# A change to a kernel

A Trainium2 kernel in raw Bass. Each change is traced through the code before it is run; then its result is given, and at the end why.

## The inputs

From the reference program:

~~~python
D_MODEL = 1024
BATCH = 1
SEQ = 256
DEPTH = 1
MEM_LEN = 256
HEAD_DIM = 128
ATTN_HEADS = 6
ATTN_KV_HEADS = 2
ATTN_GROUP = ATTN_HEADS // ATTN_KV_HEADS
WINDOW = 128
BLOCK = 128
ROPE_DIM = HEAD_DIM // 4
ROPE_THETA = 500000.0
LRU_WIDTH = 768
LRU_BLOCKS = 6
LRU_BLOCK_W = LRU_WIDTH // LRU_BLOCKS
CONV_WIDTH = 4
CONV_LEFT = CONV_WIDTH // 2
LRU_C = 8.0
MEM_HEADS = 4
N_BRANCH = 3
PEER_HEADS = 8
PEER_KEYS = 128
PEER_EXPERTS = PEER_KEYS * PEER_KEYS
PEER_QDIM = 256
PEER_HALF = PEER_QDIM // 2
PEER_TOPK = 16
PEER_CHUNK = 128
EPS = 1e-6
NEG_INF = -1e30
ATTN_Q_W = ATTN_HEADS * HEAD_DIM
ATTN_KV_W = ATTN_KV_HEADS * HEAD_DIM
MEM_Q_W = MEM_HEADS * HEAD_DIM
GATE_W = N_BRANCH * D_MODEL
IN_W = ATTN_Q_W + 2 * ATTN_KV_W + 2 * LRU_WIDTH + MEM_Q_W + GATE_W
DEPTH_2 = 2
MIX_WIDTH = 512
N_BRANCH_2 = 4
RET_HEADS = 4
RET_DK = MIX_WIDTH // RET_HEADS
RET_DV = MIX_WIDTH // RET_HEADS
RET_CHUNK = 128
ROPE_BASE = 10000.0
CONV_CH = MIX_WIDTH
CONV_WIDTH_2 = 31
SWA_HEADS = 8
def setup_inputs(seed=0):
    out = dict(first_inputs(seed))
    for name, value in second_inputs(seed + 1).items():
        if name != "x":
            out[name + "_2"] = value
    return out
def setup_inputs(seed=0):
    import zlib
    import numpy as np
    out = dict(_drawn_inputs(seed))
    spreads = {}
    factors = {'attn_sink': 8.0, 'lru_br': 2.734, 'swa_sinks_2': 2.986, 'g_mem': 2.724, 'lru_bi': 2.96}
    for name, (base, spread) in spreads.items():
        noise = np.random.default_rng([zlib.crc32(name.encode()), seed]).standard_normal(out[name].shape)
        drawn = base * np.exp(spread * noise) if base else spread * noise
        out[name] = __import__('jax').numpy.asarray(drawn.astype(out[name].dtype))
    for name, factor in factors.items():
        out[name] = (out[name] * factor).astype(out[name].dtype)
    return out
~~~

## The kernel

This version passes the check below. Parts that the changes do not touch are left out, as marked.

~~~python
import numpy as np
import concourse.bass as bass
from concourse import mybir
ALU = mybir.AluOpType
ACT = mybir.ActivationFunctionType
AXIS_X = mybir.AxisListType.X
F32 = mybir.dt.float32
F32R = mybir.dt.float32r
U32 = mybir.dt.uint32
I32 = mybir.dt.int32
P = 128
TOKENS, D = 256, 1024
TILES = TOKENS // P
KD = D // P
# ... lines 15 to 21 left out
ROPE_DIM, ROPE_THETA = 32, 500000.0
WINDOW = 128
PEER_HEADS, KEYS, TOPK = 8, 128, 16
# ... lines 25 to 34 left out
BRANCH_ORDER = (0, 1, 3, 2)
# ... lines 36 to 74 left out
def shape_constants():
# ... lines 76 to 80 left out
    half = ROPE_DIM // 2
# ... lines 82 to 117 left out
LAYER_CONSTS = ("ret_cos", "ret_sin", "swap2", "decay", "tril", "half_ones")
BIAS_CONSTS = ("bucket", "outside")
def pack(c, names):
    return np.concatenate([c[n] for n in names], axis=1)
# ... lines 122 to 131 stand in the diff
    def __init__(self, hi, lo):
        self.hi, self.lo = hi, lo
    def at(self, f):
        return Pair(f(self.hi), f(self.lo))
class Rounds:
    def __init__(self, k):
        self.k, self.unit, self.stages = k, 0, set()
    def reached(self, key, i):
        return self.unit > self.k.place_of[key, i]
    def run(self, main, sides):
        sides = list(sides)
        for _ in main:
            for s in list(sides):
                if next(s, "end") == "end":
                    sides.remove(s)
        for s in sides:
            for _ in s:
                pass
# ... lines 150 to 152 left out
def pipeline(generators, distance=2):
    waiting, live, rounds = list(generators), [], 0
    while waiting or live:
        if waiting and rounds % distance == 0:
# ... lines 157 to 164 left out
        self.e, self.sem, self.count = engine, k.sem(name), 0
    def then(self, instruction):
        self.count += 1
        instruction.then_inc(self.sem, 1)
        self.e.wait_ge(self.sem, self.count)
class Kernel:
    def __init__(self, nc, dram, out):
        self.nc, self.dram, self.out = nc, dram, out
        self.sems, self.names, self.address = {}, 0, {}
        self.top = (nc.sbuf_base + 63) // 64 * 64
        self.end = nc.sbuf_usable_end
        self.bank = [nc.alloc_psum_tensor(f"stream_bank{i}", [P, 512], F32) for i in range(STREAM_BANKS)]
        self.bank += [nc.alloc_psum_tensor(f"side_bank{i}", [P, 512], F32) for i in range(5)]
        self.free = [self.sem(f"bank_free{i}") for i in range(8)]
        self.uses, self.over, self.bank_of = [0] * 8, {}, {}
# ... lines 180 to 182 left out
        self.tiles()
    def sem(self, name):
        if name not in self.sems:
            self.sems[name] = self.nc.alloc_semaphore(name)
# ... lines 187 to 199 stand in the diff
    def width(self, n):
        return self.plan[n][1].shape[-1]
    def place(self, name, shape, dtype=F32, at=None):
        size = 4 * int(np.prod(shape[1:]))
        size = (size + 31) // 32 * 32
        if at is None:
            at = self.top
            self.top += size
        assert at + size <= self.end, (name, at + size - self.end)
        self.names += 1
        t = self.nc.alloc_sbuf_tensor_at(f"{name}_{self.names}", list(shape), dtype, offset=at)
        self.address[t.name] = at
        return t
    def addr(self, t):
        return self.address[t.name]
    def pair(self, name, shape, at=None):
# ... lines 216 to 232 left out
        self.cols = self.place("cols", [P, COLS_N])
        self.base = base = self.place("base_consts", [P, 2 * P + 1])
        self.ident, self.iota, self.inv_freq = base[:, 0:P], base[:, P:2 * P], base[:, 2 * P:2 * P + 1]
# ... lines 236 to 238 left out
        self.X = self.place("X", [P, TILES, D])
# ... lines 240 to 247 left out
    def mixer_tiles(self, phase):
        self.top = phase
# ... lines 250 to 261 left out
        self.gates = self.place("gates", [P, 24, TOKENS])
        at = self.addr(self.gates)
# ... lines 264 to 277 left out
        self.ang, self.kk = (self.place(n, [P, TOKENS], at=self.addr(self.lru_i) + 1024 * i)
                             for i, n in enumerate(("ang", "kk")))
        self.rope_tmp = self.place("rope_tmp", [P, TOKENS])
        self.x_res = self.place("x_res", [P, TILES, D], at=self.addr(self.qk))
    def peer_tiles(self, phase):
# ... lines 283 to 318 stand in the diff
        widths = {"ret_cos": TOKENS, "ret_sin": TOKENS, "swap2": P, "decay": RET_HEADS * TOKENS, "tril": P, "half_ones": P}
        at, c = 0, {}
        for n in LAYER_CONSTS:
            c[n] = self.lc[:, at:at + widths[n]]
# ... lines 323 to 326 left out
        self.bias = self.place("bias", [P, SWA_HEADS, 2 * P])
# ... lines 328 to 355 left out
        at = self.addr(self.gates2)
# ... lines 357 to 361 left out
STATS = {n: i + 1 for i, n in enumerate(("nm", "nx", "nf", "nl", "n1.0", "n2.0", "n1.1", "n2.1"))}
# ... lines 363 to 366 left out
class Head:
    def __init__(self, k, kind, h, layer=0):
        self.kind, self.h = kind, h
        if kind == "swa":
            self.place = place = h
            c, half = divmod(h, 2)
# ... lines 373 to 414 left out
def pe_program(k):
    nc, pe = k.nc, k.nc.tensor
    mm, U, at = nc.tensor.matmul, k.place_of, Rounds(k)
    unit_mm, tm_mm = k.sem("unit_mm"), k.sem("tm_mm")
    rotation, turn, tm_count = [0, 1, 2], [0], [0]
    k.mm_done = {}
    def take(b, label):
        if k.uses[b]:
            pe.wait_ge(k.free[b], k.uses[b])
        k.uses[b] += 1
        k.over[label] = (k.free[b], k.uses[b])
        k.bank_of[label] = b
        return k.bank[b]
    def mm3(out, l, r, start, stop):
        mm(out, l.hi, r.hi, start=start, stop=False)
        mm(out, l.hi, r.lo, start=False, stop=False)
        return mm(out, l.lo, r.hi, start=False, stop=stop)
# ... lines 432 to 435 left out
    def fm_unit(key, i, rhs, chunks, outs=1, ready=None):
        n = U[key, i]
        w = unit(n)
        bank = take(rotation[turn[0] % len(rotation)], (key, i))
        turn[0] += 1
        for j in range(outs):
            for c in range(chunks):
                if ready is not None:
                    pe.wait_ge(*ready(c))
                a = (j * chunks + c) * P
                last = mm3(bank[:, j * TOKENS:(j + 1) * TOKENS], w.at(lambda t: t[:, a:a + P]),
                           rhs.at(lambda t: t[:, c, :]), c == 0, c == chunks - 1)
        last.then_inc(unit_mm, 1)
        at.unit = n + 1
    def tm_unit(key, i, lhs, first, chunks, width, banks, start, stop, ready=None):
# ... lines 451 to 469 left out
        at.unit = n + 1
    def keep_warm(name):
        bank = take(SIDE + 4, ("warm", name))
        for _ in range(KEEP_WARM):
# ... lines 474 to 495 left out
        bank = take(SIDE + s.place % 2, ("score", s.number))
        for sem, count in ready:
            pe.wait_ge(sem, count)
        for (t, k0, kn), (a, _) in zip(s.segments, s.where):
# ... lines 500 to 505 left out
        bank = take(SIDE + 2, ("turn", s.number))
        pe.wait_ge(k.sem("normed"), s.number + 1)
        for (t, k0, kn), (a, _) in zip(s.segments, s.where):
# ... lines 509 to 513 left out
        bank = take(SIDE + 3, ("head", s.number))
# ... lines 515 to 524 left out
        for half in range(2):
# ... lines 526 to 528 left out
    def mixer():
# ... lines 530 to 532 left out
        for _ in norm_turns(k.m_in, "nm"):
# ... lines 534 to 573 left out
        def rope():
            for c in ROPE_ORDER:
# ... lines 576 to 581 left out
                mm(bank[:, 0:TOKENS], k.swap1, k.qk[:, c, :], start=True, stop=True).then_inc(k.sem("rope_mm"), 1)
# ... lines 583 to 594 left out
        def main():
# ... lines 596 to 611 left out
            for key, n, first, chunks in SPANS:
# ... lines 613 to 618 left out
                part = k.branch.at(lambda t: t[:, first:first + chunks, :])
# ... lines 620 to 625 left out
    def peer():
        keep_warm("nf")
        for _ in norm_turns(k.X, "nf"):
# ... lines 629 to 673 stand in the diff
            pe.wait_ge(k.sem("expert_lo"), j + 1)
            one = ep.at(lambda x: x[:, :].unsqueeze(1))
            tm_unit("peer_v", j, one, 0, 1, 1024, banks, j == 0, j == KEYS - 1)
        keep_warm("nl")
    def layer(l):
        name = lambda s: f"{s}.{l}"
        keep_warm(name("n1"))
        for _ in norm_turns(k.X, name("n1")):
# ... lines 682 to 762 left out
        def retention_head(h):
# ... lines 764 to 770 left out
            scores = k.S2[h % 2]
# ... lines 772 to 867 left out
        for _ in norm_turns(k.X, name("n2")):
# ... lines 869 to 882 left out
def act_program(k):
    nc, act = k.nc, k.nc.scalar
    activation, U, at = nc.scalar.activation, k.place_of, Rounds(k)
    unit_mm, own = k.sem("unit_mm"), Own(k, act, "act_own")
# ... lines 887 to 894 left out
    def advance(key, i):
        n = U[key, i]
        hi(n + AHEAD)
        at.unit = n + 1
        return n
    def evict(key, i, dst, func=ACT.Copy, **kw):
        n = advance(key, i)
        b = k.bank_of[key, i]
        act.wait_ge(unit_mm, n + 1)
        activation(dst, k.bank[b][:, 0:TOKENS], func, **kw).then_inc(k.free[b], 1)
# ... lines 905 to 912 left out
        for (t, h), (sem, count) in ready:
# ... lines 914 to 916 left out
        last.then_inc(k.sem("norm_squares"), 1)
        act.wait_ge(k.sem("norm_sums"), STATS[name])
        activation(r, r, ACT.Sqrt, scale=1.0 / D).then_inc(k.sem("norm_roots"), 1)
# ... lines 920 to 928 left out
    def split_hi(dst, src, sem, scale=1.0):
        activation(dst, src, ACT.Copy, scale=scale).then_inc(k.sem(sem), 1)
# ... lines 931 to 935 left out
        src, scale = (k.bank[b], s.scale) if s.bias is None else (s.S, 1.0)
# ... lines 937 to 960 left out
    def mixer():
# ... lines 962 to 964 left out
        memory = norm_hi("nm", "g_mem", k.memT)
# ... lines 966 to 968 left out
        for _ in memory:
# ... lines 970 to 991 left out
        def lru_gates(i):
            j, bank = i % LRU_BATCH, k.bank[SIDE + 4]
            for kind in range(2):
# ... lines 995 to 1001 left out
                for d in range(2):
                    last = activation(dst[:, j, d, :], bank[:, d * TOKENS:(d + 1) * TOKENS], ACT.Tanh, scale=0.5,
                                      bias=hb[:, kind * 12 + d * 6 + i:kind * 12 + d * 6 + i + 1])
# ... lines 1005 to 1040 left out
        def attention():
            while not at.reached("qm", MEM_HEADS - 1) or "rope_tables" not in at.stages:
                yield
            act.wait_ge(unit_mm, U["vm", 3] + 1)
# ... lines 1045 to 1093 left out
    def peer():
        act.wait_ge(*k.over["w_out", 1, 1])
        norm_stats("nf", k.X, [((t, h), k.over["w_out", h, t]) for h in range(2) for t in range(TILES)], k.squares2)
        for _ in norm_hi("nf", "g_ffn", k.h2T):
# ... lines 1098 to 1147 stand in the diff
                expert_hi(j + 2)
            advance("peer_v", j)
        norm_stats("nl", k.X, [((t, h), k.over["peer_v", t, h]) for t in range(TILES) for h in range(2)], k.squares2)
    def layer(l):
        name = lambda s: f"{s}.{l}"
        pieces = [(t, h) for t in range(TILES) for h in range(2)]
        if l == 0:
            ready = [(th, (k.sem("x_final"), i + 1)) for i, th in enumerate(pieces)]
# ... lines 1156 to 1158 left out
        for _ in norm_hi(name("n1"), name("norm1"), k.hT2):
# ... lines 1160 to 1165 left out
        def convolution():
# ... lines 1167 to 1185 left out
            for i in range(KM):
                act.wait_ge(k.sem("conv_normed"), KM * l + i + 1)
                own.then(activation(k.cv[:, i, :], k.cv[:, i, :], ACT.Silu, scale=k.col(name("cln_g"), i),
                                    bias=k.col(name("cln_b"), i)))
# ... lines 1190 to 1327 left out
        for _ in norm_hi(name("n2"), name("norm2"), k.hT2):
# ... lines 1329 to 1345 left out
def dve_program(k):
    nc, dve, V = k.nc, k.nc.vector, k.nc.vector
    U, at, own = k.place_of, Rounds(k), Own(k, dve, "dve_own")
    unit_mm, unit_hi, unit_lo = k.sem("unit_mm"), k.sem("unit_hi"), k.sem("unit_lo_dve")
# ... lines 1350 to 1357 left out
    def advance(key, i):
        n = U[key, i]
        lo(n + AHEAD)
        at.unit = n + 1
        return n
    def norm_sums(name):
        sq, r = k.small(name + "_sq", 2 * TILES), k.small(name + "_r", TILES)
        dve.wait_ge(k.sem("norm_squares"), STATS[name])
# ... lines 1366 to 1390 left out
        bank, label, n = k.bank[SIDE + s.place % 2], ("score", s.number), len(s.where)
# ... lines 1392 to 1423 left out
        for half in range(2):
# ... lines 1425 to 1448 left out
    def mixer():
# ... lines 1450 to 1452 left out
        memory = norm_lo("nm", "g_mem", k.memT)
# ... lines 1454 to 1456 left out
        for _ in memory:
# ... lines 1458 to 1538 left out
        def lru():
            yield from tables()
            for i in range(LRU_BLOCKS):
# ... lines 1542 to 1546 left out
                sums = k.bank[SIDE + 4][:, i % 2 * TOKENS:(i % 2 + 1) * TOKENS]
# ... lines 1548 to 1565 left out
            def add(i):
                c = ROPE_ORDER[i]
                dve.wait_ge(k.sem("rope_mul"), i + 1)
                V.tensor_tensor(k.qk[:, c, :], k.qk[:, c, :], turned(i), ALU.add).then_inc(k.free[SIDE + 2 + i % 2], 1)
# ... lines 1570 to 1590 left out
        def main():
# ... lines 1592 to 1606 left out
            for place, (key, n, first, chunks) in enumerate(SPANS):
                while key not in at.stages:
                    yield
                if place == 0:
                    dve.wait_ge(*k.over["gate", 23])
                outs = 2 if chunks == 4 else 1
                for i in range(KD // outs):
                    advance(key, i)
                    gate = k.gates[:, n * KD + i * outs:n * KD + (i + 1) * outs, :]
# ... lines 1616 to 1619 left out
                    else:
                        dve.wait_ge(unit_mm, U[key, i] + 1)
                        own.then(V.scalar_tensor_tensor(product, gate[:, 0, :], 1.0, product, ALU.add, ALU.mult))
                        V.tensor_tensor(total, total, product, ALU.add).then_inc(k.free[b], 1)
# ... lines 1624 to 1630 left out
    def top16(src, values, places):
        own.then(V.max(values[:, 0:8], src))
        own.then(V.max_index(places[:, 0:8], values[:, 0:8], src))
        own.then(V.match_replace(src, values[:, 0:8], src, -3.0e38))
        own.then(V.max(values[:, 8:16], src))
        own.then(V.max_index(places[:, 8:16], values[:, 8:16], src))
    def peer():
        norm_diag("nf")
        for _ in norm_lo("nf", "g_ffn", k.h2T):
# ... lines 1640 to 1727 stand in the diff
        for t in range(TILES):
            for h in range(2):
                cols = slice(h * 512, (h + 1) * 512)
                V.scalar_tensor_tensor(k.X[:, t, cols], k.X[:, t, cols], r[:, t:t + 1], k.g_final[:, cols], ALU.mult,
                                       ALU.mult).then_inc(k.sem("x_final"), 1)
    def layer(l):
        name = lambda s: f"{s}.{l}"
        norm_diag(name("n1"))
        for _ in norm_lo(name("n1"), name("norm1"), k.hT2):
# ... lines 1737 to 1757 left out
        def convolution():
            bank, mean, var = k.bank[SIDE + 4], k.t2[:, 0, :], k.t2[:, 1, :]
            for i in range(KM):
# ... lines 1761 to 1763 left out
                sums = bank[:, i % 2 * TOKENS:(i % 2 + 1) * TOKENS]
# ... lines 1765 to 1770 left out
                V.scalar_tensor_tensor(k.cv[:, i, :], k.cu[:, i, j:j + TOKENS], w(j), sums, ALU.mult, ALU.add).then_inc(
# ... lines 1772 to 1784 left out
            V.tensor_scalar(var, bank[:, TOKENS:2 * TOKENS], 1.0 / MIX, EPS, ALU.mult, ALU.add).then_inc(k.free[SIDE + 4], 1)
# ... lines 1786 to 1791 left out
            for i in range(KM):
# ... lines 1793 to 1795 left out
                V.tensor_tensor(k.ys.lo[:, 4 + i, :], u, k.ys.hi[:, 4 + i, :], ALU.subtract).then_inc(k.sem("conv_lo"), 1)
# ... lines 1797 to 1828 left out
            def add(c):
                dve.wait_ge(k.sem("rot_mul"), 8 * l + c + 1)
                V.tensor_tensor(k.rqk[:, c, :], k.rqk[:, c, :], turned(c), ALU.add).then_inc(k.free[SIDE + 2 + (c + 1) % 2], 1)
# ... lines 1832 to 1918 left out
        def main():
# ... lines 1920 to 1940 left out
            for place, n in enumerate(BRANCH_ORDER):
# ... lines 1942 to 1945 left out
                for i in range(KD // 2):
# ... lines 1947 to 1951 left out
                    first = BRANCH_ORDER[0] * KD + 2 * i
# ... lines 1953 to 1978 left out
        for _ in norm_lo(name("n2"), name("norm2"), k.hT2):
            pass
        for i in range(KF):
# ... lines 1982 to 1988 left out
            dve.wait_ge(unit_mm, n + 1)
            V.tensor_tensor(u, u, k.bank[k.bank_of[up]][:, 0:TOKENS], ALU.mult).then_inc(k.free[k.bank_of[up]], 1)
# ... lines 1991 to 1998 left out
def pool_program(k):
    nc, pool, G = k.nc, k.nc.gpsimd, k.nc.gpsimd
    U, at, own = k.place_of, Rounds(k), Own(k, pool, "pool_own")
    def lo(n):
# ... lines 2003 to 2006 left out
        G.tensor_tensor(k.unit_lo[s][:, 0:w], k.raw[n % RAW_SLOTS][:, 0:w], k.unit_hi[s][:, 0:w],
                        ALU.subtract).then_inc(k.sem("unit_lo_pool"), 1)
    def advance(key, i):
        n = U[key, i]
        lo(n + AHEAD)
        at.unit = n + 1
# ... lines 2013 to 2017 left out
    def mixer():
# ... lines 2019 to 2024 left out
        def rope():
# ... lines 2026 to 2029 left out
            for i, c in enumerate(ROPE_ORDER):
# ... lines 2031 to 2035 left out
                G.tensor_tensor(k.qk[:, c, :], k.qk[:, c, :], k.rope_c[:, :], ALU.mult).then_inc(k.sem("rope_mul"), 1)
                yield
        def tables():
# ... lines 2039 to 2053 left out
            G.tensor_scalar(c8, c8, -LRU_C / 2, None, ALU.mult).then_inc(k.sem("rates"), 1)
        at.run(units(("km", 4), ("vm", 4), ("va", 2), *MIXER_FM, ("gate", 24), ("p_mem", KD // 2), ("p_attn", KD),
                     ("p_lru", KD)), [tables(), rope()])
        for _ in units(("w_out", 8)):
            pass
# ... lines 2059 to 2074 stand in the diff
        name = lambda s: f"{s}.{l}"
        if l == 0:
            pool.wait_ge(k.sem("landed_layer_consts"), 16)
        pool.wait_ge(k.sem("landed_ws"), 16 * (l + 1))
        for i in range(4):
            cols = slice(i * P, (i + 1) * P)
            last = G.tensor_tensor(k.ws[:, cols], k.ws[:, cols], k.tril, ALU.mult)
        last.then_inc(k.sem("ws_masked"), 1)
        def gating_norm():
            while not at.reached(name("gv"), 3):
                yield
            for t in range(TILES):
# ... lines 2087 to 2092 left out
                G.tensor_tensor(v, v, k.lnb[:, MIX:], ALU.add).then_inc(k.sem("gvn"), 1)
# ... lines 2094 to 2098 left out
        def retention():
            for c in range(8):
# ... lines 2101 to 2103 left out
                G.tensor_tensor(k.rqk[:, c, :], k.rqk[:, c, :], k.ret_cos, ALU.mult).then_inc(k.sem("rot_mul"), 1)
# ... lines 2105 to 2111 left out
        for _ in units((name("w_out"), 8)):
# ... lines 2113 to 2116 left out
        for _ in units((name("ffn_out"), KF)):
# ... lines 2118 to 2122 left out
def sp_program(k):
    nc, sp, a, U = k.nc, k.nc.sync, k.dram, k.place_of
    dma = nc.sync.dma_start
    def load(n):
        if n >= RAW_SLOTS:
            sp.wait_ge(*k.lo_ready[n - RAW_SLOTS])
        dma(k.raw[n % RAW_SLOTS][:, 0:k.width(n)], k.plan[n][1]).then_inc(k.sem(f"landed_raw{n % RAW_SLOTS}"), 16)
    loaded = [0]
    def load_until(n):
        while loaded[0] < n:
            load(loaded[0])
            loaded[0] += 1
    def fetch(dst, src, landed):
        dma(dst, src).then_inc(k.sem(landed), 16)
# ... lines 2137 to 2149 left out
    load_until(U["p_attn", 0] + 6)
    sp.wait_ge(k.sem("pv"), HEADS_MIXER)
    fetch(k.x_res[:, :, :], a["x"], "landed_x_res")
    load_until(U["peer_q", 0] + 6)
# ... lines 2154 to 2161 stand in the diff
    fetch(k.lc[:, :], a["layer_consts"], "landed_layer_consts")
    layer_weights(0)
    fetch(k.bias_consts[:, :], a["bias_consts"], "landed_bias_consts")
    fetch(k.rel_bias[0:BUCKETS, :], a["rel_bias"], "landed_bias_consts")
    load_until(U["cg.0", 0] + 19)
    scratch = nc.dram_tensor("bias_scratch", [SWA_HEADS * P * SKEW], F32, kind="Internal").ap()
    sp.wait_ge(*k.over["bias", SWA_HEADS - 2])
    sp.wait_ge(*k.over["bias", SWA_HEADS - 1])
    fetch(scratch.rearrange("(h p m) -> p h m", h=SWA_HEADS, p=P), k.bias_rows[:, :, :], "landed_bias_rows")
    for h in range(SWA_HEADS):
        load_until(U["cg.0", 0] + 19 + h)
        if h == 0:
            sp.wait_ge(k.sem("landed_bias_rows"), 16)
# ... lines 2175 to 2177 left out
    for l in range(1, LAYERS):
        load_until(U[f"cg.{l}", 0] + 6)
        for t in range(TILES):
            for h in range(2):
                sp.wait_ge(*k.over[f"ffn_out.{l - 1}", t, h])
        layer_weights(l)
    load_until(len(k.plan))
    last = f"ffn_out.{LAYERS - 1}"
    for t in range(TILES):
        for h in range(2):
            cols = slice(h * 512, (h + 1) * 512)
            sp.wait_ge(*k.over[last, t, h])
            dma(k.out[:, t, cols], k.X[:, t, cols]).then_inc(k.sem("written"), 16)
    sp.wait_ge(k.sem("written"), 16 * 2 * TILES)
# ... lines 2192 to 2196 left out
    def add(key, array):
        src = a[array]
        for i in range(src.shape[0]):
            plan.append(((key, i), src[i]))
# ... lines 2201 to 2309 left out
~~~

## The check

Each version is built for the chip and then run in the instruction-level simulator with its race detector on. The run must end, and the outputs must be finite and agree with the reference within bounds. A version can fail by a data race, a semaphore race, a deadlock, NaN or inf, wrong values, a read of memory that it has not written, or a refusal by the build. The simulator fills memory that was never written with NaN and refuses most reads of bytes that still belong to an earlier tile. The race detector takes semaphore waits and drains, with what follows from them, as order. Queue order serves between TensorE's matmuls and transposes, except in the row-tile case below; on another engine it does not order a compute instruction's write after an earlier compute instruction's read, whatever the distance. It also counts as data races, when nothing orders them, two engines on one PSUM bank and 32-partition quadrant, reads included; two matmuls from different row tiles of one tiling mode into one bank and quadrant; and two Pool instructions in which different Q7 cores both read or both write the same 16 partitions, the cores being counted from each operand's start partition. A wait on an engine's compute instruction covers its earlier compute instructions. Most reads of SBUF or PSUM bytes last written under another tensor's name are refused, padding included.

## Change 1, to the kernel above

~~~diff
--- before.py
+++ after.py
@@ -122,10 +122,21 @@
 STREAM_BANKS, SIDE = 3, 3
 RAW_SLOTS, SPLIT_SLOTS = 3, 4
 AHEAD = SPLIT_SLOTS - 1
-HOTS, GROUP = 3, 4
+SETS, GROUP = 3, 4
+GROUPS = TOKENS // GROUP
+GATES_FROM, GATES_OVER = 55, 70
+SLOTS_EXP, SLOTS_TURN = (21, 46), (28, 54)
 HEADS_MIXER = MEM_HEADS + Q_HEADS
 TOKEN_MAJOR = ("vm", "va", "w_out", "peer_v", "rv", "gv", "sv", "ffn_out")
-LATE = 70 * 1024
+TOPK_AT = 72 * 1024
+def built_in(g):
+    return GATES_FROM + g * GATES_OVER // GROUPS
+def groups_built(r):
+    return [g for g in range(GROUPS) if built_in(g) == r]
+def tokens_gated(r):
+    return GROUP * sum(built_in(g) + 2 <= r for g in range(GROUPS))
+def units_gated(r):
+    return sum(tokens_gated(j) > 0 for j in range(r + 1))
 def wide(ap, n):
     return ap.unsqueeze(2).to_broadcast([ap.shape[0], ap.shape[1], n])
 class Pair:
@@ -187,13 +198,15 @@
         return self.sems[name]
     def lo_count(self):
         U = self.place_of
-        alone = [(U["peer_u", LATE // 1024] + AHEAD, U["cg.0", 0] + AHEAD)]
+        alone = [(U["peer_v", 0] + AHEAD, U["cg.0", 0] + AHEAD)]
         alone += [(U[f"gt.{l}", 0] - 8 + AHEAD, U[f"ffn_out.{l}", KF - 1] + 1 + AHEAD) for l in range(LAYERS)]
         self.lo_engine, self.lo_ready = [], []
         counts = {"dve": 0, "pool": 0}
         for n in range(len(self.plan)):
             turns = 2 if U["p_attn", 0] + AHEAD <= n < U["peer_q", 0] + AHEAD else 8
             by = "dve" if n % turns == 0 or any(a <= n < b for a, b in alone) else "pool"
+            if U["peer_u", 0] + AHEAD <= n < U["peer_v", 0] + AHEAD:
+                by = "pool"
             counts[by] += 1
             self.lo_engine.append(by)
             self.lo_ready.append((self.sem(f"unit_lo_{by}"), counts[by]))
@@ -283,36 +296,39 @@
         self.top = phase
         self.experts = self.place("experts", [P, KEYS, TOKENS])
         self.h2T = self.pair("h2T", [P, KD, TOKENS])
-        self.slot_T = self.place("slot_T", [P, 3, TOKENS])
+        self.slot_T = self.place("slot_T", [P, 4, TOKENS])
+        self.gate_hi = self.place("gate_hi", [P, TOKENS], F32R, at=self.addr(self.slot_T) + 3 * 4 * TOKENS)
+        x, tail = self.addr(self.X), self.top
+        first, second = (x, x + 3072, tail), (x + 1024, x + 4096, x + 6144)
+        self.distance = [self.place(f"distance{i}", [P, 2, P], at=first[i]) for i in range(SETS)]
+        self.first_hot = [self.place(f"first_hot{i}", [P, 2, P], F32R, at=first[i]) for i in range(SETS)]
+        self.second_hot = [self.place(f"second_hot{i}", [P, 2, 2, P], F32R, at=second[i]) for i in range(SETS)]
         hot = self.addr(self.h2T.hi)
-        self.first_hot = [self.place(f"first_hot{i}", [P, GROUP, P], at=hot + 2048 * i) for i in range(HOTS)]
-        self.second_hot = [self.place(f"second_hot{i}", [P, GROUP, P], at=hot + 2048 * (HOTS + i)) for i in range(HOTS)]
-        self.minus_key = self.place("minus_key", [P, TOKENS], at=hot + 4096 * HOTS)
         self.epair = [self.pair(f"expert_pair{i}", [P, TOKENS], at=hot + i * 2048) for i in range(3)]
         self.g_final = self.place("g_final", [P, D], at=hot + 8192)
         ex = self.addr(self.experts)
         self.squares2 = self.place("squares2", [P, TILES, D], at=ex)
-        at = [ex + LATE]
-        def in_late(name, shape, dtype=F32):
+        at = [ex + TOPK_AT]
+        def in_experts(name, shape, dtype=F32):
             t = self.place(name, shape, dtype, at=at[0])
             at[0] += 4 * int(np.prod(shape[1:]))
             assert at[0] <= ex + 128 * 1024
             return t
         HP = 2 * PEER_HEADS
-        self.queries = in_late("queries", [P, HP, TOKENS])
-        self.sub_keys = in_late("sub_keys", [P, HP, KEYS])
-        self.scores = in_late("key_scores", [P, HP, KEYS])
-        self.top_v = in_late("top_v", [P, HP, TOPK])
-        self.top_i = in_late("top_i", [P, HP, TOPK], U32)
-        self.top_f = in_late("top_f", [P, HP, TOPK])
-        self.pairs = in_late("pair_sums", [P, PEER_HEADS, TOPK, TOPK])
-        self.hot = in_late("hot", [P, PEER_HEADS, TOPK, TOPK])
-        self.best_v = in_late("best_v", [P, PEER_HEADS, TOPK])
-        self.best_p = in_late("best_p", [P, PEER_HEADS, TOPK], U32)
-        self.part_u = in_late("part_u", [P, PEER_HEADS, TOPK], U32)
-        self.part_f = in_late("part_f", [P, PEER_HEADS, TOPK])
-        self.picked = in_late("picked", [P, 3, PEER_HEADS, TOPK])
-        self.gate_sums = in_late("gate_sums", [P, PEER_HEADS])
+        self.queries = in_experts("queries", [P, HP, TOKENS])
+        self.sub_keys = in_experts("sub_keys", [P, HP, KEYS])
+        self.scores = [in_experts(f"key_scores{t}", [P, HP, KEYS]) for t in range(TILES)]
+        self.top_v = in_experts("top_v", [P, HP, TOPK])
+        self.top_i = in_experts("top_i", [P, HP, TOPK], U32)
+        self.top_f = in_experts("top_f", [P, HP, TOPK])
+        self.pairs = in_experts("pair_sums", [P, PEER_HEADS, TOPK, TOPK])
+        self.hot = self.place("hot", [P, PEER_HEADS, TOPK, TOPK], at=self.addr(self.pairs))
+        self.best_v = in_experts("best_v", [P, PEER_HEADS, TOPK])
+        self.best_p = in_experts("best_p", [P, PEER_HEADS, TOPK], U32)
+        self.part_u = in_experts("part_u", [P, PEER_HEADS, TOPK], U32)
+        self.part_f = in_experts("part_f", [P, PEER_HEADS, TOPK])
+        self.picked = in_experts("picked", [P, 3, PEER_HEADS, TOPK])
+        self.gate_sums = in_experts("gate_sums", [P, PEER_HEADS])
     def layer_tiles(self, phase):
         self.top = phase
         self.lc = self.place("layer_consts", [P, self.dram["layer_consts"].shape[-1]])
@@ -629,45 +645,44 @@
             pass
         for i in range(2 * PEER_HEADS):
             fm_unit("peer_q", i, k.h2T, KD, ready=chunks_of("nf") if i == 0 else None)
-        def topk():
-            for t in range(TILES):
-                for b4 in range(4):
-                    bank = take(SIDE + b4, ("scores", t, b4))
-                    if t == 0 and b4 == 0:
-                        pe.wait_ge(*k.over["peer_q", 2 * PEER_HEADS - 1])
-                        pe.wait_ge(k.sem("landed_sub_keys"), 16)
-                    for j in range(4):
-                        i = 4 * b4 + j
-                        last = mm(bank[:, j * P:(j + 1) * P], k.queries[:, i, t * P:(t + 1) * P], k.sub_keys[:, i, :],
-                                  start=True, stop=True)
-                    last.then_inc(k.sem("scores_mm"), 1)
-                yield
-                for _ in range(2 * PEER_HEADS + PEER_HEADS + 6 + 4):
-                    yield
-                bank = take(SIDE + 4, ("slots", t))
-                pe.wait_ge(k.sem("slots_picked"), t + 1)
-                for j in range(3):
-                    last = nc.tensor.transpose(bank[:, j * P:(j + 1) * P],
-                                               k.picked[:, j, :, :].rearrange("p a b -> p (a b)"), k.ident)
-                last.then_inc(k.sem("slots_turned"), 1)
-                yield
-            at.stages.add("topk")
-        def activations():
-            for j in range(KEYS):
-                while j == LATE // 1024 and "topk" not in at.stages:
-                    yield
-                fm_unit("peer_u", j, k.h2T, KD)
-                yield
-        at.run(activations(), [topk()])
-        for n in range(TOKENS // GROUP):
-            fh, sh = k.first_hot[n % HOTS], k.second_hot[n % HOTS]
-            bank = take(SIDE + n % 4, ("hot", n))
-            pe.wait_ge(k.sem("hot_dve"), n + 1)
-            pe.wait_ge(k.sem("hot_pool"), n + 1)
-            pe.wait_ge(k.sem("hot_act"), n + 1)
-            for j in range(GROUP):
-                last = mm(bank[:, j * P:(j + 1) * P], fh[:, j, :], sh[:, j, :], start=True, stop=True)
-            last.then_inc(k.sem("hot_mm"), 1)
+        def scores(t):
+            for b4 in range(4):
+                bank = take(SIDE + b4, ("scores", t, b4))
+                for j in range(4):
+                    i = 4 * b4 + j
+                    last = mm(bank[:, j * P:(j + 1) * P], k.queries[:, i, t * P:(t + 1) * P], k.sub_keys[:, i, :],
+                              start=True, stop=True)
+                last.then_inc(k.sem("scores_mm"), 1)
+        def turn_slots(t):
+            bank = take(SIDE + 4, ("slots", t))
+            pe.wait_ge(k.sem("slots_picked"), t + 1)
+            for j in range(3):
+                last = nc.tensor.transpose(bank[:, j * P:(j + 1) * P],
+                                           k.picked[:, j, :, :].rearrange("p a b -> p (a b)"), k.ident)
+            last.then_inc(k.sem("slots_turned"), 1)
+        def spread_gates(g):
+            bank = take(SIDE + g % 3, ("gates", g))
+            for half in range(2):
+                n = 2 * g + half
+                first, second = k.first_hot[n % SETS], k.second_hot[n % SETS]
+                pe.wait_ge(k.sem("first_hot"), n + 1)
+                pe.wait_ge(k.sem("second_hot"), n + 1)
+                for j in range(2):
+                    out = bank[:, (2 * half + j) * P:(2 * half + j + 1) * P]
+                    mm(out, first[:, j, :], second[:, j, 0, :], start=True, stop=False)
+                    last = mm(out, first[:, j, :], second[:, j, 1, :], start=False, stop=True)
+                last.then_inc(k.sem("gates_mm"), 1)
+        pe.wait_ge(*k.over["peer_q", 2 * PEER_HEADS - 1])
+        pe.wait_ge(k.sem("landed_sub_keys"), 16)
+        scores(0)
+        for r in range(KEYS):
+            fm_unit("peer_u", r, k.h2T, KD)
+            if r == 1:
+                scores(1)
+            if r in SLOTS_TURN:
+                turn_slots(SLOTS_TURN.index(r))
+            for g in groups_built(r - 1):
+                spread_gates(g)
         banks = [[take(SIDE + 2 * t + h, ("peer_v", t, h)) for h in range(2)] for t in range(TILES)]
         for j in range(KEYS):
             ep = k.epair[j % 3]
@@ -1098,50 +1113,71 @@
             pass
         for i in range(2 * PEER_HEADS):
             evict("peer_q", i, k.queries[:, i, :])
-        def topk():
-            for t in range(TILES):
-                for b4 in range(4):
-                    act.wait_ge(k.sem("scores_mm"), 4 * t + b4 + 1)
-                    activation(k.scores[:, 4 * b4:4 * b4 + 4, :],
-                               k.bank[SIDE + b4][:, :].rearrange("p (a k) -> p a k", a=4), ACT.Copy).then_inc(k.free[SIDE + b4], 1)
-                yield
-                for _ in range(2 * PEER_HEADS + PEER_HEADS + 6 + 1):
-                    yield
-                gate = k.picked[:, 2, :, :]
-                act.wait_ge(k.sem("gate_diff"), t + 1)
-                activation(gate, gate, ACT.Exp).then_inc(k.sem("gate_exp"), 1)
-                yield
-                yield
-                yield
-                act.wait_ge(k.sem("slots_turned"), t + 1)
-                activation(k.slot_T[:, :, t * P:(t + 1) * P],
-                           k.bank[SIDE + 4][:, 0:3 * P].rearrange("p (a k) -> p a k", a=3), ACT.Copy).then_inc(k.free[SIDE + 4], 1)
-                yield
-            at.stages.add("topk")
-        def activations():
-            for j in range(KEYS):
-                while j == LATE // 1024 and "topk" not in at.stages:
-                    yield
-                evict("peer_u", j, k.experts[:, j, :], ACT.Gelu_apprx_tanh)
-                yield
-        at.run(activations(), [topk()])
-        act.wait_ge(*k.over["slots", 1])
-        own.then(activation(k.minus_key[:, :], k.slot_T[:, 1, :], ACT.Copy, scale=-1.0))
-        for n in range(TOKENS // GROUP):
-            sh = k.second_hot[n % HOTS]
-            if n >= HOTS:
-                act.wait_ge(k.sem("hot_mm"), n - HOTS + 1)
-            for j in range(GROUP - 1):
-                t = n * GROUP + j
-                last = activation(sh[:, j, :], k.iota, ACT.Abs, bias=k.minus_key[:, t:t + 1])
+        def score_rows(t):
+            for b4 in range(4):
+                act.wait_ge(k.sem("scores_mm"), 4 * t + b4 + 1)
+                activation(k.scores[t][:, 4 * b4:4 * b4 + 4, :],
+                           k.bank[SIDE + b4][:, :].rearrange("p (a k) -> p a k", a=4), ACT.Copy).then_inc(k.free[SIDE + b4], 1)
+        def gate_exp(t):
+            gate = k.picked[:, 2, :, :]
+            act.wait_ge(k.sem("gate_diff"), t + 1)
+            activation(gate, gate, ACT.Exp).then_inc(k.sem("gate_exp"), 1)
+        def slot_columns(t):
+            cols = slice(t * P, (t + 1) * P)
+            act.wait_ge(k.sem("slots_turned"), t + 1)
+            own.then(activation(k.slot_T[:, 0:3, cols], k.bank[SIDE + 4][:, 0:3 * P].rearrange("p (a k) -> p a k", a=3),
+                                ACT.Copy))
+            activation(k.gate_hi[:, cols], k.slot_T[:, 2, cols], ACT.Copy).then_inc(k.free[SIDE + 4], 1)
+        def first_keys(g, half):
+            n, tokens = 2 * g + half, 2 - half
+            if n == 0:
+                act.wait_ge(k.sem("landed_x_out"), 16 * 2 * TILES)
+            if n >= SETS:
+                act.wait_ge(k.sem("gates_mm"), n - SETS + 1)
+            away, hot = k.distance[n % SETS], k.first_hot[n % SETS]
+            for j in range(tokens):
+                t = g * GROUP + 2 * half + j
+                last = activation(away[:, j, :], k.iota, ACT.Abs, scale=-1.0, bias=k.slot_T[:, 0, t:t + 1])
             own.then(last)
-            activation(sh[:, 0:GROUP - 1, :], sh[:, 0:GROUP - 1, :], ACT.Relu, scale=-1.0, bias=1.0).then_inc(k.sem("hot_act"), 1)
+            activation(hot[:, 0:tokens, :], away[:, 0:tokens, :], ACT.Relu, scale=-1.0, bias=1.0).then_inc(
+                k.sem("first_hot"), 1)
+        def evict_gated(r):
+            b, m = k.bank_of["peer_u", r], tokens_gated(r)
+            act.wait_ge(unit_mm, U["peer_u", r] + 1)
+            if m:
+                if units_gated(r) > 2:
+                    act.wait_ge(k.sem("unit_gated"), units_gated(r) - 2)
+                last = activation(k.bank[SIDE + 3][:, r % 2 * TOKENS:r % 2 * TOKENS + m], k.bank[b][:, 0:m],
+                                  ACT.Gelu_apprx_tanh)
+            if m < TOKENS:
+                last = activation(k.experts[:, r, m:], k.bank[b][:, m:TOKENS], ACT.Gelu_apprx_tanh)
+            last.then_inc(k.free[b], 1)
         def expert_hi(j):
+            if j == 0:
+                act.wait_ge(unit_mm, U["peer_u", KEYS - 1] + 1)
+                act.wait_ge(*k.over["gates", GROUPS - 1])
+            if j == 1:
+                act.wait_ge(k.sem("unit_gated"), units_gated(KEYS - 1))
             if j >= 3:
                 act.wait_ge(unit_mm, U["peer_v", j - 3] + 1)
             split_hi(k.epair[j % 3].hi[:, :], k.experts[:, j, :], "expert_hi")
-        act.wait_ge(*k.over["hot", TOKENS // GROUP - 1])
-        expert_hi(0)
+        score_rows(0)
+        for r in range(KEYS):
+            advance("peer_u", r)
+            groups = groups_built(r)
+            for g in groups:
+                first_keys(g, 0)
+            if r == KEYS - 1:
+                expert_hi(0)
+            evict_gated(r)
+            for g in groups:
+                first_keys(g, 1)
+            if r == 1:
+                score_rows(1)
+            if r in SLOTS_EXP:
+                gate_exp(SLOTS_EXP.index(r))
+            if r in SLOTS_TURN:
+                slot_columns(SLOTS_TURN.index(r))
         expert_hi(1)
         for j in range(KEYS):
             if j + 2 < KEYS:
@@ -1640,88 +1676,102 @@
             pass
         for i in range(2 * PEER_HEADS):
             advance("peer_q", i)
-        def topk():
+        def topk(t):
             pair_shape, hot_shape, best_shape = list(k.pairs.shape), list(k.hot.shape), list(k.best_v.shape)
-            for t in range(TILES):
-                yield
-                for i in range(2 * PEER_HEADS):
-                    if i % 4 == 0:
-                        dve.wait_ge(*k.over["scores", t, i // 4])
-                    top16(k.scores[:, i, :], k.top_v[:, i, :], k.top_i[:, i, :])
-                    yield
-                own.then(V.tensor_copy(k.top_f[:, :, :], k.top_i[:, :, :]))
-                v4 = k.top_v[:, :, :].rearrange("p (h two) k -> p h two k", two=2)
-                own.then(V.tensor_tensor(k.pairs[:, :, :, :], v4[:, :, 0, :].unsqueeze(3).to_broadcast(pair_shape),
-                                         v4[:, :, 1, :].unsqueeze(2).to_broadcast(pair_shape), ALU.add))
-                for h in range(PEER_HEADS):
-                    top16(k.pairs[:, h, :, :].rearrange("p a b -> p (a b)"), k.best_v[:, h, :], k.best_p[:, h, :])
-                    yield
-                f4 = k.top_f[:, :, :].rearrange("p (h two) k -> p h two k", two=2)
-                part_u, part_f, best_p, hot = k.part_u[:, :, :], k.part_f[:, :, :], k.best_p[:, :, :], k.hot[:, :, :, :]
-                for part in range(2):
-                    if part == 0:
-                        own.then(V.tensor_single_scalar(part_u, best_p, 4, ALU.logical_shift_right))
-                    else:
-                        own.then(V.tensor_single_scalar(part_u, best_p, 15, ALU.bitwise_and))
-                    own.then(V.tensor_copy(part_f, part_u))
-                    own.then(V.tensor_tensor(hot, part_f.unsqueeze(3).to_broadcast(hot_shape),
-                                             k.iota[:, 0:TOPK].unsqueeze(1).unsqueeze(1).to_broadcast(hot_shape),
-                                             ALU.is_equal))
-                    yield
-                    own.then(V.tensor_tensor(hot, hot, f4[:, :, part, :].unsqueeze(2).to_broadcast(hot_shape), ALU.mult))
-                    yield
-                    own.then(V.tensor_reduce(k.picked[:, part, :, :], hot, AXIS_X, ALU.add))
-                    yield
-                gate, sums = k.picked[:, 2, :, :], k.gate_sums[:, :]
-                V.tensor_tensor(gate, k.best_v[:, :, :], k.best_v[:, :, 0:1].to_broadcast(best_shape),
-                                ALU.subtract).then_inc(k.sem("gate_diff"), 1)
-                yield
-                yield
-                dve.wait_ge(k.sem("gate_exp"), t + 1)
-                own.then(V.tensor_reduce(sums, gate, AXIS_X, ALU.add))
-                own.then(V.reciprocal(sums, sums))
-                V.tensor_tensor(gate, gate, sums.unsqueeze(2).to_broadcast(best_shape), ALU.mult).then_inc(
-                    k.sem("slots_picked"), 1)
-                yield
-                yield
-                dve.wait_ge(*k.over["slots", t])
-                yield
-            at.stages.add("topk")
-        def activations():
-            for j in range(KEYS):
-                while j == LATE // 1024 and "topk" not in at.stages:
-                    yield
-                advance("peer_u", j)
-                yield
-        at.run(activations(), [topk()])
-        def apply_gates(n):
-            view = k.experts[:, :, n * GROUP:(n + 1) * GROUP]
-            dve.wait_ge(k.sem("hot_mm"), n + 1)
-            V.tensor_tensor(view, view, k.bank[SIDE + n % 4][:, :].rearrange("p (t j) -> p j t", t=GROUP),
-                            ALU.mult).then_inc(k.free[SIDE + n % 4], 1)
-        dve.wait_ge(*k.over["peer_u", KEYS - 1])
-        for n in range(TOKENS // GROUP):
-            fh = k.first_hot[n % HOTS]
-            if n >= HOTS:
-                dve.wait_ge(k.sem("hot_mm"), n - HOTS + 1)
-            for j in range(GROUP - 1):
-                t = n * GROUP + j
-                last = V.tensor_scalar(fh[:, j, :], k.iota, k.slot_T[:, 0, t:t + 1], k.slot_T[:, 2, t:t + 1],
-                                       ALU.is_equal, ALU.mult)
-            last.then_inc(k.sem("hot_dve"), 1)
-            if n:
-                apply_gates(n - 1)
-        apply_gates(TOKENS // GROUP - 1)
+            for i in range(2 * PEER_HEADS):
+                if i % 4 == 0:
+                    dve.wait_ge(*k.over["scores", t, i // 4])
+                top16(k.scores[t][:, i, :], k.top_v[:, i, :], k.top_i[:, i, :])
+            own.then(V.tensor_copy(k.top_f[:, :, :], k.top_i[:, :, :]))
+            v4 = k.top_v[:, :, :].rearrange("p (h two) k -> p h two k", two=2)
+            own.then(V.tensor_tensor(k.pairs[:, :, :, :], v4[:, :, 0, :].unsqueeze(3).to_broadcast(pair_shape),
+                                     v4[:, :, 1, :].unsqueeze(2).to_broadcast(pair_shape), ALU.add))
+            for h in range(PEER_HEADS):
+                top16(k.pairs[:, h, :, :].rearrange("p a b -> p (a b)"), k.best_v[:, h, :], k.best_p[:, h, :])
+            if t:
+                dve.wait_ge(*k.over["slots", t - 1])
+            gate, sums = k.picked[:, 2, :, :], k.gate_sums[:, :]
+            V.tensor_tensor(gate, k.best_v[:, :, :], k.best_v[:, :, 0:1].to_broadcast(best_shape),
+                            ALU.subtract).then_inc(k.sem("gate_diff"), 1)
+            f4 = k.top_f[:, :, :].rearrange("p (h two) k -> p h two k", two=2)
+            part_u, part_f, best_p, hot = k.part_u[:, :, :], k.part_f[:, :, :], k.best_p[:, :, :], k.hot[:, :, :, :]
+            for part in range(2):
+                if part == 0:
+                    own.then(V.tensor_single_scalar(part_u, best_p, 4, ALU.logical_shift_right))
+                else:
+                    own.then(V.tensor_single_scalar(part_u, best_p, 15, ALU.bitwise_and))
+                own.then(V.tensor_copy(part_f, part_u))
+                own.then(V.tensor_tensor(hot, part_f.unsqueeze(3).to_broadcast(hot_shape),
+                                         k.iota[:, 0:TOPK].unsqueeze(1).unsqueeze(1).to_broadcast(hot_shape),
+                                         ALU.is_equal))
+                own.then(V.tensor_tensor(hot, hot, f4[:, :, part, :].unsqueeze(2).to_broadcast(hot_shape), ALU.mult))
+                own.then(V.tensor_reduce(k.picked[:, part, :, :], hot, AXIS_X, ALU.add))
+            dve.wait_ge(k.sem("gate_exp"), t + 1)
+            own.then(V.tensor_reduce(sums, gate, AXIS_X, ALU.add))
+            own.then(V.reciprocal(sums, sums))
+            V.tensor_tensor(gate, gate, sums.unsqueeze(2).to_broadcast(best_shape), ALU.mult).then_inc(
+                k.sem("slots_picked"), 1)
+        iota = k.bank[SIDE + 4][:, 3 * P:4 * P]
+        def second_keys(g, half):
+            n = 2 * g + half
+            if n == 0:
+                dve.wait_ge(k.sem("landed_x_out"), 16 * 2 * TILES)
+            if n >= SETS:
+                dve.wait_ge(k.sem("gates_mm"), n - SETS + 1)
+            if half:
+                t = g * GROUP + GROUP - 1
+                V.tensor_scalar(k.first_hot[n % SETS][:, 1, :], iota, k.slot_T[:, 0, t:t + 1], None, ALU.is_equal)
+            for j in range(2):
+                t = g * GROUP + 2 * half + j
+                last = V.scalar_tensor_tensor(k.second_hot[n % SETS][:, j, :, :],
+                                              iota.unsqueeze(1).to_broadcast([P, 2, P]), k.slot_T[:, 1, t:t + 1],
+                                              k.slot_T[:, 2:4, t:t + 1].to_broadcast([P, 2, P]), ALU.is_equal, ALU.mult)
+            last.then_inc(k.sem("second_hot"), 1)
+        def apply_gates(g, r):
+            tokens = slice(g * GROUP, (g + 1) * GROUP)
+            gates = k.bank[SIDE + g % 3][:, :].rearrange("p (t j) -> p j t", t=GROUP)
+            dve.wait_ge(k.sem("gates_mm"), 2 * g + 2)
+            V.tensor_copy(k.experts[:, r:, tokens], gates[:, r:, :])
+            dve.wait_ge(*k.over["peer_u", r - 1])
+            V.tensor_tensor(k.experts[:, 0:r, tokens], k.experts[:, 0:r, tokens], gates[:, 0:r, :], ALU.mult).then_inc(
+                k.free[SIDE + g % 3], 1)
+        def gate_unit(r):
+            m = tokens_gated(r)
+            if m == 0:
+                return
+            row = k.experts[:, r, 0:m]
+            dve.wait_ge(*k.over["peer_u", r])
+            dve.wait_ge(*k.over["gates", m // GROUP - 1])
+            V.tensor_tensor(row, row, k.bank[SIDE + 3][:, r % 2 * TOKENS:r % 2 * TOKENS + m], ALU.mult).then_inc(
+                k.sem("unit_gated"), 1)
         def expert_lo(j):
             dve.wait_ge(k.sem("expert_hi"), j + 1)
             ep = k.epair[j % 3]
             V.tensor_tensor(ep.lo[:, :], k.experts[:, j, :], ep.hi[:, :], ALU.subtract).then_inc(k.sem("expert_lo"), 1)
+        V.tensor_copy(iota, k.iota)
+        for t in range(TILES):
+            topk(t)
+        for t in range(TILES):
+            cols = slice(t * P, (t + 1) * P)
+            dve.wait_ge(*k.over["slots", t])
+            own.then(V.tensor_tensor(k.slot_T[:, 2, cols], k.slot_T[:, 2, cols], k.slot_T[:, 3, cols], ALU.subtract))
+        for r in range(KEYS):
+            advance("peer_u", r)
+            if r:
+                gate_unit(r - 1)
+            for g in groups_built(r - 2):
+                apply_gates(g, r)
+            for g in groups_built(r):
+                second_keys(g, 0)
+                second_keys(g, 1)
         expert_lo(0)
+        gate_unit(KEYS - 1)
         expert_lo(1)
         for j in range(KEYS):
             if j + 2 < KEYS:
                 expert_lo(j + 2)
             advance("peer_v", j)
+        dve.wait_ge(k.sem("landed_x_back"), 16 * 2 * TILES)
         add_wide("peer_v", KEYS - 1)
         r = norm_sums("nl")
         dve.wait_ge(k.sem("landed_g_final"), 16)
@@ -2059,16 +2109,6 @@
     def peer():
         for _ in units(("peer_q", 2 * PEER_HEADS), ("peer_u", KEYS)):
             pass
-        pool.wait_ge(*k.over["slots", TILES - 1])
-        pool.wait_ge(k.sem("unit_mm"), U["peer_u", KEYS - 1] + 1)
-        for n in range(TOKENS // GROUP):
-            fh, sh, t = k.first_hot[n % HOTS], k.second_hot[n % HOTS], n * GROUP + GROUP - 1
-            if n >= HOTS:
-                pool.wait_ge(k.sem("hot_mm"), n - HOTS + 1)
-            G.tensor_scalar(fh[:, GROUP - 1, :], k.iota, k.slot_T[:, 0, t:t + 1], k.slot_T[:, 2, t:t + 1], ALU.is_equal,
-                            ALU.mult)
-            G.tensor_scalar(sh[:, GROUP - 1, :], k.iota, k.slot_T[:, 1, t:t + 1], None, ALU.is_equal).then_inc(
-                k.sem("hot_pool"), 1)
         for _ in units(("peer_v", KEYS)):
             pass
     def layer(l):
@@ -2154,8 +2194,20 @@
     sp.wait_ge(k.sem("norm_turned"), TURNS["nf"] + KD // 2)
     sp.wait_ge(k.sem("norm_hi"), TURNS["nf"] + KD // 2)
     fetch(k.sub_keys[:, :, :], a["sub_keys"].rearrange("p (a k) -> p a k", a=2 * PEER_HEADS), "landed_sub_keys")
-    load_until(U["peer_v", 0] + 6)
-    sp.wait_ge(*k.over["hot", TOKENS // GROUP - 1])
+    x_scratch = nc.dram_tensor("x_scratch", [P, TILES, D], F32, kind="Internal").ap()
+    pieces = [(t, slice(h * 512, (h + 1) * 512)) for t in range(TILES) for h in range(2)]
+    sp.wait_ge(k.sem("norm_squares"), STATS["nf"])
+    for i, (t, cols) in enumerate(pieces):
+        load_until(U["peer_u", 0] + 8 + i)
+        fetch(x_scratch[:, t, cols], k.X[:, t, cols], "landed_x_out")
+    load_until(U["peer_v", 0] + 4)
+    sp.wait_ge(k.sem("gates_mm"), 2 * GROUPS)
+    sp.wait_ge(k.sem("landed_x_out"), 16 * 2 * TILES)
+    for i, (t, cols) in enumerate(pieces):
+        load_until(U["peer_v", 0] + 4 + i)
+        fetch(k.X[:, t, cols], x_scratch[:, t, cols], "landed_x_back")
+    load_until(U["peer_v", 0] + 10)
+    sp.wait_ge(k.sem("unit_mm"), U["peer_u", KEYS - 1] + 1)
     fetch(k.g_final[:, :], a["g_final"], "landed_g_final")
     load_until(U["cg.0", 0] + 6)
     sp.wait_ge(k.sem("x_final"), 4)
~~~

### Trace

1. The hunks, in the diff's order.
 - Constants: `GROUPS` = 64, `built_in`, `tokens_gated`, `units_gated`, `TOPK_AT` = 72 KiB.
 - `lo_count`: every `peer_u` low part goes to Pool.
 - `peer_tiles`: `slot_T` gets 4 rows. `gate_hi` (F32R) is placed inside it. `distance`, `first_hot` and `second_hot` lie over `X` plus a tail. `scores` is doubled and `hot` lies over `pairs`.
 - PE: `scores`, `turn_slots` and `spread_gates` between `peer_u` units; banks 3 to 5 for gates.
 - ACT: `score_rows`, `gate_exp`, `slot_columns`, `first_keys`, `evict_gated`, which writes bank 6.
 - DVE: `topk`, iota in bank 7, `second_keys`, `apply_gates`, `gate_unit`.
 - Pool: the one-hot block is removed, with its waits.
 - SP: `X` goes to `x_scratch` and back; a new wait precedes `g_final`.

2. Group arithmetic. `built_in(0)` = 55, `built_in(1)` = 56, `built_in(32)` = 90, `built_in(63)` = 55 + 4410 // 64 = 123. PE spreads group 63 after unit 124 and DVE applies it at r = 125, inside 128 trips. `tokens_gated(56)` = 0, `tokens_gated(57)` = 4, and `tokens_gated(127)` = 256. No group is lost.

3. Top-k space in `experts`: queries 16384, sub_keys 8192, two scores 16384, three top arrays 3072, pairs 8192, four best and part arrays 2048, picked 1536, sums 32, in all 55840. 73728 + 55840 = 129568, below 131072. The first write that may enter this area is at row 57 or later (`V.tensor_copy(k.experts[:, r:, tokens]...)`, r = 57), after DVE finished both `topk` calls; units 0 to 54 stop at 55 KiB. PE's reads of queries and keys are closed by DVE's wait on `k.over["scores", 1, 3]`. The total SBUF top cannot be formed, since `phase` is hidden; growth is 2048 bytes.

4. Overlay on `X`, offsets in bytes: first 0 to 1024, 3072 to 4096, and the tail; second 1024 to 3072, 4096 to 6144, 6144 to 8192. They are disjoint. The DMA out of `X` precedes the first hot writes: both ACT and DVE wait for `landed_x_out` at 64 when n = 0. The return waits `gates_mm` = 128, and `add_wide` waits `landed_x_back`. Closed.

5. `distance` and `first_hot` share bytes. Abs writes `away`, Relu reads `away` and writes `hot`. For half = 1, ACT handles token 0 and DVE writes `first_hot[:, 1, :]` under its own name, so PE reads only bytes last written as `first_hot`. Reuse waits `gates_mm` at n - 2, and PE had waited for both hot semaphores. Closed.
 `hot` over `pairs`: `is_equal` writes all of `hot` before it is read, and the next `topk` rewrites `pairs` first. Closed.

6. Does every read of `slot_T` see bytes written as `slot_T`? `slot_T` is [P, 4, 256]; row 3 occupies offsets 3072 to 4096. `slot_columns(t)` writes `k.slot_T[:, 0:3, cols]`, rows 0 to 2. It then runs `activation(k.gate_hi[:, cols], k.slot_T[:, 2, cols], ACT.Copy)`. `gate_hi` is a separate tensor from `place`, with its own number in its name, at `addr(slot_T) + 3 * 4 * TOKENS`, that is offset 3072. So row 3 is last written under the name `gate_hi`.
 DVE then reads `k.slot_T[:, 3, cols]` in the subtract, ordered by `dve.wait_ge(*k.over["slots", t])`. The order is right, and the name is not. No instruction ever writes row 3 as `slot_T`. The check refuses most reads of bytes last written under another tensor's name. The same applies to `k.slot_T[:, 2:4, t:t + 1]` in `second_keys`. No branch avoids the t = 0 subtract: it follows the two `topk` calls.
 The values themselves would be right: row 2 becomes gate minus its F32R part and row 3 is the F32R part, both in second_hot's two halves.

7. Is this subtract reached? DVE `topk(0)` needs scores 0 (before unit 0). ACT at r = 21 gives `gate_exp`, PE transposes at r = 28, ACT copies at r = 28. `topk(1)` waits slots 0, `gate_exp(1)` comes at r = 46, the turn at r = 54. Low parts of `peer_u` come from Pool, so PE is not starved while DVE is in `topk`. No cycle appears, so the subtract is reached.

8. Bank 7 holds iota in columns 384 to 511. The transposes write columns 0 to 383, after `slots_picked`, which follows the iota copy in DVE. DVE's iota reads in `second_keys` follow `over["slots", 1]`. What orders the copy against the warm matmuls is partly in left-out norm lines.

9. Bank 6 between ACT and DVE. At unit r, `evict_gated` writes half r % 2 of `k.bank[SIDE + 3]` after `unit_gated` reaches `units_gated(r) - 2`, that is after unit r - 2 was gated. DVE's `gate_unit(r - 1)` reads the other half of the same bank. Take r = 60: units_gated = 4 and ACT waits for 2 (units 57 and 58); DVE may be reading unit 59's half. Could another chain order them? PE's unit 60 itself waits for its low part, from Pool, and for ACT's release of its stream bank. `first_keys(g, 0)` waits `gates_mm` 2g - 2, fed by DVE work of about iteration r - 2, before `gate_unit(r - 1)`. Nothing closes it. The Trainium skill's page "PSUM — Partial Sum Buffer" says two engines on one bank and quadrant collide even at disjoint columns. This is a second fault, a data race, first possible at r = 58.

10. Bank 6 at the end. `expert_lo(0)` precedes `gate_unit(127)`. PE's first `peer_v` unit waits `expert_lo` 1 and writes banks 3 to 6, while `take` of bank 6 counts only the score releases. The read in `gate_unit(127)` is not visibly ordered before it; `tm_unit`'s body is left out.

11. The remaining places. `apply_gates` copies rows from r and multiplies rows below r; `gate_unit(r - 1)` ran just before, on groups applied earlier, so no token is gated twice. `expert_hi(0)` at r = 127 waits the last `peer_u` matmul and group 63, which do not depend on eviction 127. No deadlock.

12. Weighing. Two faults stand. The cross-name read of `slot_T` row 3 is certain on every schedule and is met by DVE before its unit loop, before any trip with gated tokens. The bank 6 race between ACT and DVE comes later, from unit 58 on. The forecast is a refused read of bytes that belong to `gate_hi`, with the bank race as the alternative.

Verdict before the run: it reads memory that it has not written, or goes out of bounds (chance of passing: 7 in 100).

### Result

The version read memory that it had not written, or went out of bounds.

~~~text
RuntimeError: Attempt to read data for sbuf tensor slot_T_55_103 (id: 60) accessed memory that's potentially conflicting with
  - gate_hi_56_104 (line 223, 
~~~

## Trying a fix

Step 6 found it: slot_T_55_103 (id: 60) is read where gate_hi_56_104 wrote row 3; the entry naming line 223 is cut. The repair tried here uses separate F32R bytes and a copy into row 3. Steps 9 and 10 add bank 6 ordering, mended by a tighter wait and earlier `gate_unit(KEYS - 1)`.

~~~diff
--- before.py
+++ after.py
@@ -298,5 +298,4 @@
         self.h2T = self.pair("h2T", [P, KD, TOKENS])
         self.slot_T = self.place("slot_T", [P, 4, TOKENS])
-        self.gate_hi = self.place("gate_hi", [P, TOKENS], F32R, at=self.addr(self.slot_T) + 3 * 4 * TOKENS)
         x, tail = self.addr(self.X), self.top
         first, second = (x, x + 3072, tail), (x + 1024, x + 4096, x + 6144)
@@ -330,4 +329,5 @@
         self.picked = in_experts("picked", [P, 3, PEER_HEADS, TOPK])
         self.gate_sums = in_experts("gate_sums", [P, PEER_HEADS])
+        self.gate_hi = in_experts("gate_hi", [P, TOKENS], F32R)
     def layer_tiles(self, phase):
         self.top = phase
@@ -1128,5 +1128,6 @@
             own.then(activation(k.slot_T[:, 0:3, cols], k.bank[SIDE + 4][:, 0:3 * P].rearrange("p (a k) -> p a k", a=3),
                                 ACT.Copy))
-            activation(k.gate_hi[:, cols], k.slot_T[:, 2, cols], ACT.Copy).then_inc(k.free[SIDE + 4], 1)
+            own.then(activation(k.gate_hi[:, cols], k.slot_T[:, 2, cols], ACT.Copy))
+            activation(k.slot_T[:, 3, cols], k.gate_hi[:, cols], ACT.Copy).then_inc(k.free[SIDE + 4], 1)
         def first_keys(g, half):
             n, tokens = 2 * g + half, 2 - half
@@ -1146,6 +1147,6 @@
             act.wait_ge(unit_mm, U["peer_u", r] + 1)
             if m:
-                if units_gated(r) > 2:
-                    act.wait_ge(k.sem("unit_gated"), units_gated(r) - 2)
+                if units_gated(r) > 1:
+                    act.wait_ge(k.sem("unit_gated"), units_gated(r) - 1)
                 last = activation(k.bank[SIDE + 3][:, r % 2 * TOKENS:r % 2 * TOKENS + m], k.bank[b][:, 0:m],
                                   ACT.Gelu_apprx_tanh)
@@ -1765,6 +1766,6 @@
                 second_keys(g, 0)
                 second_keys(g, 1)
+        gate_unit(KEYS - 1)
         expert_lo(0)
-        gate_unit(KEYS - 1)
         expert_lo(1)
         for j in range(KEYS):
~~~

Row 3 is now written as `slot_T`, and its last copy releases bank 7 before DVE reads it. `gate_hi` ends at 130592, below 131072, and its bytes are overwritten only after both slot releases. ACT unit r waits for gating of r - 1, which needs no later ACT work, so no cycle appears. PE's `peer_v` start now follows the last bank 6 read. Hidden warm-bank code and PSUM handling of iota remain the main risks. Chance of passing: 76 in 100.

The patched version passed the check.

The run confirms the patch as a whole; it was not run on a chip. It removes the name fault, but the copy puts into row 3 the values that it already held, so this part only quiets the check. The bank 6 hunks do change the order. Separate F32R bytes are not strictly needed: by the check's rule, the copy into `k.slot_T[:, 3, cols]` could lie over the old bytes. The tighter wait gives up the overlap of ACT's write for unit r with `gate_unit(r - 1)`. Neither bank 6 hunk was tested alone, and step 10 rests on the left-out body of `tm_unit`.

## Why change 1 failed

The deciding rule is the check's: most reads of SBUF or PSUM bytes last written under another tensor's name are refused. Before the change `slot_T` had three rows, all written by ACT as `slot_T`, and no other tensor placed in `peer_tiles` lay over them.

For this fault only the checker objects. The code orders the read through `k.over["slots", t]`, and row 3 held the intended 4-byte values (chip not run).

The trace in hindsight. The forecast was right. Step 6 decided it, and step 7 showed that DVE gets there.

Step 1 overstates one hunk, and step 7 repeats it. The range in `lo_count` runs from `U["peer_u", 0] + AHEAD` to `U["peer_v", 0] + AHEAD`, so the first three `peer_u` low parts keep the older rule and the first three of `peer_v` go to Pool. Step 7's conclusion survives, because DVE issues any of those first three in `advance("peer_q", i)`, before `topk`.

The failing run stopped before the bank 6 overlap of step 9 could show. That race stands in the failing version (`gate_unit(57)` against ACT's write for unit 58), and the Trainium skill's page "PSUM — Partial Sum Buffer" makes it harmful on a chip. In the patched version ACT waits until unit r - 1 is gated, which closes it, and `gate_unit(KEYS - 1)` now precedes the `expert_lo` count that PE awaits. The pass agrees with both orders, but no run showed either fault.

Step 8 rests partly on left-out norm lines. The patched version ran clean there, which does not name the lines that give the order.

To carry over. When a change lays a second tensor over bytes of another, list for each shared range the name under which it was last written and the name under which each later read takes it. A correct semaphore order and correct bytes do not satisfy a check that follows names.
